# A change to a kernel

A Trainium2 kernel in Tile. Each change is traced through the code before it is run; then its result is given, and at the end why.

## The inputs

From the reference program:

~~~python
D_MODEL = 1024
BATCH = 1
SEQ = 512
DEPTH = 2
RET_HEADS = 4
RET_DK = 128
RET_DV = 128
FOX_HEADS = 8
FOX_DH = 64
D_FF = 2816
CHUNK = 128
Q_BLOCK = 128
ROPE_BASE = 10000.0
EPS = 1e-6
RET_QK = RET_HEADS * RET_DK
RET_V = RET_HEADS * RET_DV
FOX_W = FOX_HEADS * FOX_DH
IN_SPLITS = (RET_QK, RET_QK, RET_V, RET_V, FOX_W, FOX_W, FOX_W, FOX_HEADS, D_MODEL, D_MODEL)
IN_COLS = sum(IN_SPLITS)
kernel_name = "hybrid_retention_forgetting_attention_macaron"
_drawn_inputs = setup_inputs
def setup_inputs(seed: int = 0) -> dict:
    key = jax.random.key(seed)
    ks = jax.random.split(key, 16)
    f32 = jnp.float32
    def nrm(k, shape, fan_in):
        return jax.random.normal(k, shape, f32) * (fan_in ** -0.5)
    def gain(k, shape):
        return 1.0 + 0.02 * jax.random.normal(k, shape, f32)
    return {
        "x": jax.random.normal(ks[0], (BATCH, SEQ, D_MODEL), f32),
        "norm_ffn1": gain(ks[1], (DEPTH, D_MODEL)),
        "w_ffn1_in": nrm(ks[2], (DEPTH, D_MODEL, 2 * D_FF), D_MODEL),
        "w_ffn1_out": nrm(ks[3], (DEPTH, D_FF, D_MODEL), D_FF),
        "norm_mix": gain(ks[4], (DEPTH, D_MODEL)),
        "w_in": nrm(ks[5], (DEPTH, D_MODEL, IN_COLS), D_MODEL),
        "b_forget": jax.random.uniform(ks[6], (DEPTH, FOX_HEADS), f32, minval=1.0, maxval=4.0),
        "ret_norm": gain(ks[7], (DEPTH, RET_V)),
        "w_o_ret": nrm(ks[8], (DEPTH, RET_V, D_MODEL), RET_V),
        "w_o_fox": nrm(ks[9], (DEPTH, FOX_W, D_MODEL), FOX_W),
        "w_out": nrm(ks[10], (DEPTH, D_MODEL, D_MODEL), D_MODEL),
        "norm_ffn2": gain(ks[11], (DEPTH, D_MODEL)),
        "w_ffn2_in": nrm(ks[12], (DEPTH, D_MODEL, 2 * D_FF), D_MODEL),
        "w_ffn2_out": nrm(ks[13], (DEPTH, D_FF, D_MODEL), D_FF),
        "norm_final": gain(ks[14], (D_MODEL,)),
    }
def setup_inputs(seed=0):
    import zlib
    import numpy as np
    out = dict(_drawn_inputs(seed))
    spreads = {}
    factors = {'norm_ffn1': 3.833,
     'norm_mix': 2.747,
     'ret_norm': 6.456,
     'norm_ffn2': 5.226,
     'norm_final': 2.872}
    for name, (base, spread) in spreads.items():
        noise = np.random.default_rng([zlib.crc32(name.encode()), seed]).standard_normal(out[name].shape)
        drawn = base * np.exp(spread * noise) if base else spread * noise
        out[name] = __import__('jax').numpy.asarray(drawn.astype(out[name].dtype))
    for name, factor in factors.items():
        out[name] = (out[name] * factor).astype(out[name].dtype)
    return out
~~~

## The kernel

This version passes the check below. Lines that stand in the diff are not repeated here, as marked.

~~~python
from contextlib import ExitStack
import concourse.bass as bass
from concourse import mybir
from concourse._compat import with_exitstack
F32 = mybir.dt.float32
FR = mybir.dt.float32r
AF = mybir.ActivationFunctionType
ALU = mybir.AluOpType
AX = mybir.AxisListType
PSUM = bass.MemoryType.PSUM
DRAM = bass.MemoryType.DRAM
P = 128
T = 512
D = 1024
KD = D // P
TB = T // P
DEPTH = 2
DFF = 2816
NFF = DFF // P
FF_PARTS = ((0, 12), (12, 10))
RH = 4
FH = 8
FD = 64
EPS = 1e-6
NEG = -1e30
# ... lines 26 to 33 stand in the diff
    tc,
    x,
    norm_ffn1,
    w_ffn1_in,
    w_ffn1_out,
    norm_mix,
    w_in,
    b_forget,
    ret_norm,
    w_o_ret,
    w_o_fox,
    w_out,
    norm_ffn2,
    w_ffn2_in,
    w_ffn2_out,
    norm_final,
    c_cos,
# ... lines 51 to 57 stand in the diff
    nc = tc.nc
# ... lines 59 to 78 stand in the diff
    load(ident, c_ident)
    NV = 6 * KD + DEPTH * 4
    gvec = const.tile([P, P], F32, name="gvec")
    G.memset(gvec, 0.0)
    load(gvec[0:DEPTH * KD], norm_ffn1.rearrange("l (m p) -> (l m) p", p=P))
    gcol = const.tile([P, P], F32, name="gcol")
    ones = const.tile([P, P], F32, name="ones")
# ... lines 86 to 92 stand in the diff
        c = (n * DEPTH + l) * KD + m
        return gcol[:, c:c + 1]
    def rgain(l, h):
# ... lines 96 to 102 stand in the diff
        for n, v in ((1, norm_mix), (2, norm_ffn2)):
            load(
                gvec[n * DEPTH * KD:(n + 1) * DEPTH * KD, :],
                v.rearrange("l (m p) -> (l m) p", p=P),
# ... lines 107 to 118 stand in the diff
        S.copy(hi, src)
        (lo_eng or V).tensor_tensor(out=lo, in0=src, in1=hi.bitcast(F32), op=ALU.subtract)
    def rows(w, r0, r1, c0, c1):
        return w[r0:r1, c0:c1].rearrange("(k p) c -> p k c", p=P)
    def halves(nm, dims, idx):
        n = dims[0] * dims[1]
        res = []
        for i, a in enumerate(idx):
            h = wp.tile([P, 1024], FR, tag="wH", bufs=WB, name=f"wH_{nm}{i}")
            lo = wp.tile([P, 1024], FR, tag="wL", bufs=WB, name=f"wL_{nm}{i}")
            h3, l3 = (
                x[:, 0:n].rearrange("p (k c) -> p k c", k=dims[0]) for x in (h, lo)
            )
            split(a, h3, l3)
            res.append((h3, l3))
        return res
    def staged(nm, parts, nk, nc_):
        w = wp.tile([P, 2048], F32, tag="wst", bufs=2, name=f"wst_{nm}")
        w = w[:, 0:nk * nc_].rearrange("p (k c) -> p k c", k=nk)
        for ks, cs, src in parts:
            load(w[:, ks, cs], src)
        return w
    ALL = slice(None)
    def pair(nm, parts, nk=KD):
        w = staged(nm, parts, nk, 2 * P)
        return halves(nm, (nk, P), [w[:, :, j * P:(j + 1) * P] for j in range(2)])
    def cols2(w, c, r0=0, r1=D):
        return [(ALL, ALL, rows(w, r0, r1, c, c + 2 * P))]
    def mm3(o, wh, wl, mh, ml, first, last):
        PE.matmul(o, wh, mh, start=first, stop=False)
        PE.matmul(o, wh, ml, start=False, stop=False)
        PE.matmul(o, wl, mh, start=False, stop=last)
    def proj(o, w, mvH, mvL, k0=0, nk=KD, first=True, last=True):
        h, lo = w
        for k in range(nk):
            mm3(
                o, h[:, k0 + k], lo[:, k0 + k], mvH[k], mvL[k],
                first and k == 0, last and k == nk - 1,
            )
    def proj_tok(o, b, w, k0, nk, last_k, mvH, mvL):
        h, lo = w
        bs = slice(b * P, (b + 1) * P)
        for k in range(nk):
            kk = k0 + k
            PE.matmul(o, mvH[kk][:, bs], h[:, k], start=kk == 0, stop=False)
            PE.matmul(o, mvH[kk][:, bs], lo[:, k], start=False, stop=False)
            PE.matmul(o, mvL[kk][:, bs], h[:, k], start=False, stop=kk == last_k)
# ... lines 166 to 197 stand in the diff
    def rpow(sums, count, nm):
        n = sums.shape[1]
        ms, r = small([P, n], f"ms{nm}"), small([P, n], f"rs{nm}")
        V.tensor_scalar(
            out=ms, in0=sums, scalar1=1.0 / count, scalar2=EPS, op0=ALU.mult, op1=ALU.add
        )
        G.tensor_tensor(out=r, in0=ms, in1=mhalf[:, 0:n], op=ALU.pow)
# ... lines 205 to 211 stand in the diff
            c = (f0 + j) * P
            if j == 0 and first:
                cha, chb = first
            else:
                cha = pair(f"{nm}a{f0 + j}", cols2(w, c))
                chb = None
            sil = []
# ... lines 219 to 239 stand in the diff
        return uH, uL
    def lazy_stats():
        got = []
        def R():
            if not got:
                got.append(stats()[1])
            return got[0]
        return R
    def ffn(l, which, w_i, w_o, nxt, first=None):
        R = lazy_stats()
        for pi, (f0, nf) in enumerate(FF_PARTS):
            uH, uL = ffn_in(R, w_i[l], f0, nf, f"f{which}{l}", first if pi == 0 else None)
            if first and pi == 0:
# ... lines 253 to 259 stand in the diff
                        f"o{which}{l}_{f0}_{m0}_{q}",
                        cols2(w_o[l], m0 * P, r0, r0 + half * P), half,
                    )
                    for jj in range(2):
                        u0 = q * half
                        proj(
                            os_[jj], ch[jj], uH[u0:u0 + half], uL[u0:u0 + half],
                            nk=half, first=q == 0, last=q == 1,
                        )
                for jj in range(2):
                    m = m0 + jj
                    V.scalar_tensor_tensor(
                        out=xs[m], in0=os_[jj], scalar=0.5, in1=xs[m],
                        op0=ALU.mult, op1=ALU.add,
                    )
                    if pi == 1:
                        prep(nxt[0], nxt[1], m)
    def ffn_last(l, w_i, w_o):
        R = lazy_stats()
        xt = []
# ... lines 280 to 294 stand in the diff
                        )
                    S.copy(xt[b][n], o)
        def add(b, n, o, c0=0, c1=T):
            xv = xt[b][n][:, c0:c1]
            V.scalar_tensor_tensor(
                out=xv, in0=o, scalar=0.5, in1=xv, op0=ALU.mult, op1=ALU.add
            )
            return xv
        f0, nf = FF_PARTS[0]
# ... lines 304 to 310 stand in the diff
                w = staged(nm, [(ALL, ALL, rows(w_o[l], r0, r0 + 4 * P, n * T, (n + 1) * T))], 4, T)
                for i, wh in enumerate(halves(nm, (2, T), [w[:, 0:2], w[:, 2:4]])):
                    for b in range(TB):
                        proj_tok(os_[b], b, wh, k0 + 2 * i, 2, nf - 1, uH, uL)
            for b in range(TB):
                add(b, n, os_[b])
        f0, nf = FF_PARTS[1]
        uH, uL = ffn_in(R, w_i[l], f0, nf, f"f2{l}")
        wl = [[], []]
        for n in range(2):
            for k0 in range(0, nf, 4):
                nk = min(4, nf - k0)
                r0 = (f0 + k0) * P
                w = staged(
                    f"oz_{n}_{k0}",
# ... lines 326 to 342 stand in the diff
        def finish(b, cols):
            s1 = small([P, 1], "s1")
            V.tensor_reduce(out=s1, in_=ss[b][:, 0:cols], op=ALU.add, axis=AX.X)
            r1 = rpow(s1, D, "f")
            for n in range(2):
                if n == 0:
                    S.activation(xt[b][n], xt[b][n], AF.Copy, scale=r1)
                else:
                    V.tensor_scalar(
                        out=xt[b][n], in0=xt[b][n], scalar1=r1, scalar2=None, op0=ALU.mult
                    )
                load(out[0, b * P:(b + 1) * P, n * T:(n + 1) * T], xt[b][n])
        for b in range(TB - 1):
            out_block(b, 0)
        for b in range(TB - 1):
            out_block(b, 1, col=1)
            finish(b, 2)
        b = TB - 1
        out_block(b, 0)
        out_block(b, 1, 0, T // 2, col=1)
        out_block(b, 1, T // 2, T, col=2)
        finish(b, 3)
# ... lines 365 to 449 stand in the diff
                got.extend(pair(
                    f"fqk{l}{p}",
                    [(ALL, slice(0, P), rows(w, 0, D, C_FQ + p * P, C_FQ + (p + 1) * P)),
                     (ALL, slice(P, 2 * P), rows(w, 0, D, C_FK + p * P, C_FK + (p + 1) * P))],
# ... lines 454 to 537 stand in the diff
                if jj == 0:
                    c0 = (C_GR, C_GF)[gi]
# ... lines 540 to 546 stand in the diff
        rqks = {}
        sgs = {}
        yH, yL = [None] * RH, [None] * RH
        def rqk(h):
            got = []
# ... lines 552 to 558 stand in the diff
                CR, SR = rot
                if n == 0:
                    got.extend(pair(
                        f"rqk{l}{h}",
                        [(ALL, slice(0, P), rows(w, 0, D, C_RQ + h * P, C_RQ + (h + 1) * P)),
                         (ALL, slice(P, 2 * P), rows(w, 0, D, C_RK + h * P, C_RK + (h + 1) * P))],
# ... lines 565 to 576 stand in the diff
        def rgate(h0):
            got = []
            def one(jj):
                if jj == 0:
# ... lines 581 to 626 stand in the diff
            done = 0
            for i, f in enumerate(main):
                f()
                upto = (i + 1) * len(fill) // len(main)
# ... lines 631 to 650 stand in the diff
                 (slice(4, 8), ALL, rows(w_o_fox[l], 0, 4 * P, m * P, (m + 2) * P))],
# ... lines 652 to 700 stand in the diff
        V.tensor_copy(xs[m], o)
    class Pieces:
        def __init__(self, got, i):
            self.got, self.i = got, i
        def __getitem__(self, at):
            return self.got[at[1]][self.i]
    first = [[(Pieces(g, 0), Pieces(g, 1)) for g in gg] for gg in first]
    for l in range(DEPTH):
        ffn(l, 1, w_ffn1_in, w_ffn1_out, (1, l), first if l == 0 else None)
        mix(l)
        if l + 1 < DEPTH:
            ffn(l, 2, w_ffn2_in, w_ffn2_out, (0, l + 1))
        else:
            ffn_last(l, w_ffn2_in, w_ffn2_out)
def _tables():
    import numpy as np
    f = np.float32
    half = P // 2
    inv = np.power(f(10000.0), -np.arange(0, P, 2, dtype=f) / f(P)).astype(f)
    ang = (np.arange(T, dtype=f)[:, None] * inv[None, :]).astype(f)
    cos, sin = np.cos(ang).astype(f).T, np.sin(ang).astype(f).T
    c_cos = np.concatenate([cos, cos], 0)
    c_sin = np.concatenate([sin, -sin], 0)
    lg = np.log1p(-np.exp2(-5.0 - np.arange(RH)))
    diff = np.arange(T)[None, :] - np.arange(P)[:, None]
    dec = np.where(diff >= 0, np.exp(lg[:, None, None] * np.maximum(diff, 0)), 0.0) * P ** -0.5
    i = np.arange(P)
    return {
        "c_cos": np.ascontiguousarray(c_cos, dtype=f),
# ... lines 730 to 749 stand in the diff
        a = np.ascontiguousarray(inputs[name] if name in inputs else tables[name])
        arrays[f"in_{name}"] = a
        args.append(
            nc.dram_tensor(f"in_{name}", a.shape, mybir.dt.from_np(a.dtype), kind="ExternalInput").ap()
        )
    o = nc.dram_tensor("out_0", (1, T, D), F32, kind="ExternalOutput").ap()
    with tile.TileContext(nc) as tc:
        trunk(tc, *args, o)
    r = run_bass_kernel_spmd(nc, [arrays], core_ids=[0])
    return r.results[0]["out_0"]
~~~

## The check

Each version is built for the chip and then run in the instruction-level simulator with its race detector on. The run must end, and the outputs must be finite and agree with the reference within bounds. A version can fail by a data race, a semaphore race, a deadlock, NaN or inf, wrong values, a read of memory that it has not written, or a refusal by the build. The simulator fills memory that was never written with NaN and refuses most reads of bytes that still belong to an earlier tile. Tile gives a tile its slot at its first write; tiles of one tag take their slots in the order in which the code first writes them, while other ready work may be reordered; a deadlock over slots is found when the kernel is built. The race detector takes semaphore waits and drains, with what follows from them, as order. Queue order serves between TensorE's matmuls and transposes, except in the row-tile case below; on another engine it does not order a compute instruction's write after an earlier compute instruction's read, whatever the distance. It also counts as data races, when nothing orders them, two engines on one PSUM bank and 32-partition quadrant, reads included; two matmuls from different row tiles of one tiling mode into one bank and quadrant; and two Pool instructions in which different Q7 cores both read or both write the same 16 partitions, the cores being counted from each operand's start partition. A wait on an engine's compute instruction covers its earlier compute instructions. Most reads of SBUF or PSUM bytes last written under another tensor's name are refused, padding included.

## Change 1, to the kernel above

~~~diff
--- before.py
+++ after.py
@@ -26,8 +26,8 @@
 C_RQ, C_RK, C_RV, C_RG = 0, 512, 1024, 1536
 C_FQ, C_FK, C_FV, C_FF = 2048, 2560, 3072, 3584
 C_GR, C_GF = 3592, 4616
-NS = 78
-WB = 3
+SLOTS = {"x": 8, "xh": 16, "v": 8, "o": 8, "g": 8, "r": 3, "qk": 8, "a": 8, "t": 5}
+WB = 4
 @with_exitstack
 def trunk(
     ctx: ExitStack,
@@ -51,7 +51,6 @@
     c_sin,
     c_decay,
     c_mask,
-    c_tri,
     c_ident,
     out,
 ):
@@ -59,20 +58,23 @@
     V, S, G, PE = nc.vector, nc.scalar, nc.gpsimd, nc.tensor
     const = ctx.enter_context(tc.tile_pool(name="const", bufs=1))
     wp = ctx.enter_context(tc.tile_pool(name="wp", bufs=1))
-    sp = ctx.enter_context(tc.tile_pool(name="sp", bufs=NS))
+    sp = ctx.enter_context(tc.tile_pool(name="sp", bufs=1))
     tp = ctx.enter_context(tc.tile_pool(name="tp", bufs=2))
     dp = ctx.enter_context(tc.tile_pool(name="dp", bufs=2, space=DRAM))
     ps = ctx.enter_context(tc.tile_pool(name="ps", bufs=1, space=PSUM))
-    def st(name, dt=F32):
-        return sp.tile([P, T], dt, tag="s", name=name)
-    def blocks(name, dt=F32):
-        return st(name, dt).rearrange("p (b t) -> p b t", b=TB)
+    def st(tag, name, dt=F32):
+        return sp.tile([P, T], dt, tag=tag, bufs=SLOTS[tag], name=name)
+    def wide(name, dt=F32):
+        return sp.tile([P, 10 * P], dt, tag="wide", bufs=4, name=name)
+    def wide_pair(name):
+        t = wide(name, FR)
+        return t[:, 0:T], t[:, T:2 * T]
     def small(shape, name, dt=F32, bufs=2):
         return tp.tile(shape, dt, tag=name, bufs=bufs, name=name)
     def pst(tag, bufs, name):
         return ps.tile([P, T], F32, tag=tag, bufs=bufs, name=name)
-    def acc(name):
-        return pst("acc", 4, name)
+    def acc(name, other=False):
+        return pst("lg", 2, name) if other else pst("acc", 3, name)
     def load(dst, src):
         nc.sync.dma_start(dst, src)
     ident = const.tile([P, P], F32, name="ident")
@@ -86,7 +88,6 @@
     G.memset(ones, 1.0)
     mhalf = const.tile([P, TB], F32, name="mhalf")
     G.memset(mhalf, -0.5)
-    tri = const.tile([P, P], F32, name="tri")
     identR = const.tile([P, P], FR, name="identR")
     maskR = const.tile([P, P], FR, name="maskR")
     def gain(n, l, m):
@@ -96,7 +97,7 @@
         c = 6 * KD + l * 4 + h
         return gcol[:, c:c + 1]
     def gains(a, b):
-        o = pst("pt", 1, "gT")
+        o = pst("pt", 2, "gT")
         PE.transpose(o[:, 0:P], gvec, ident)
         V.tensor_copy(gcol[:, a:b], o[:, a:b])
     def rest_of_constants():
@@ -107,12 +108,11 @@
             )
         load(gvec[6 * KD:NV, :], ret_norm.rearrange("l (m p) -> (l m) p", p=P))
         gains(DEPTH * KD, NV)
-        load(tri, c_tri)
-        m32 = st("m32")
+        m32 = st("t", "m32")
         load(m32[:, 0:P], c_mask)
         S.copy(maskR, m32[:, 0:P])
         S.copy(identR, ident)
-    xs = [st(f"x{m}") for m in range(KD)]
+    xs = [st("x", f"x{m}") for m in range(KD)]
     xH, xL = [None] * KD, [None] * KD
     sqa = [None]
     def split(src, hi, lo, lo_eng=None):
@@ -166,32 +166,34 @@
     def prep(n, l, m, src=None):
         g = gain(n, l, m)
         src = xs[m] if src is None else src
-        xH[m], xL[m] = st(f"xH{m}", FR), st(f"xL{m}", FR)
+        xH[m], xL[m] = st("xh", f"xH{m}", FR), st("xh", f"xL{m}", FR)
         S.activation(xH[m], src, AF.Copy, scale=g)
         V.scalar_tensor_tensor(
             out=xL[m], in0=src, scalar=g, in1=xH[m].bitcast(F32),
             op0=ALU.mult, op1=ALU.subtract,
         )
-        sq = st(f"sq{m}")
+        sq = st("a", f"sq{m}")
         S.activation(sq, src, AF.Square)
         if m == 0:
             sqa[0] = sq
         else:
             G.tensor_tensor(out=sqa[0], in0=sqa[0], in1=sq, op=ALU.add)
     def to_dram(cols, n, nm):
-        o = pst("pt", 1, f"{nm}T")
+        o = pst("pt", 2, f"{nm}T")
         PE.transpose(o[0:n, 0:P], cols, ident)
         sb = small([P, P], "rowsT")
         V.tensor_copy(sb[0:n], o[0:n, 0:P])
         d = dp.tile([n, P], F32, tag=f"d{n}", name=f"{nm}_d")
         load(d, sb[0:n])
         return d
-    def bcast(d, r, nm):
-        t = st(nm)
-        load(t, d[r:r + TB].rearrange("(o b) t -> o (b t)", o=1).to_broadcast([P, T]))
+    def bcast(row, tag, nm):
+        t = st(tag, nm)
+        load(t, row.to_broadcast([P, T]))
         return t
-    def rstd(src, count, nm):
-        o = pst("sm", 1, f"{nm}s")
+    def flat(d):
+        return d.rearrange("(o b) t -> o (b t)", o=1)
+    def rstd(src, count, nm, tag="po", bufs=1):
+        o = pst(tag, bufs, f"{nm}s")
         for b in range(TB):
             PE.matmul(o[:, b:b + 1], src[:, b * P:(b + 1) * P], ones[:, 0:1], start=True, stop=True)
         return rpow(o[:, 0:TB], count, nm)
@@ -205,7 +207,12 @@
         return r
     def stats():
         rtok = rstd(sqa[0], D, "x")
-        return rtok, bcast(to_dram(rtok, TB, "r"), 0, "R")
+        return rtok, bcast(flat(to_dram(rtok, TB, "r")), "r", "R")
+    def u_pair(i):
+        if i < 4:
+            return wide_pair(f"u{i}")
+        tag = "o" if i < 8 else "v"
+        return st(tag, f"uH{i}", FR), st(tag, f"uL{i}", FR)
     def ffn_in(R, w, f0, nf, nm, first=None):
         uH, uL = [], []
         for j in range(0, nf, 2):
@@ -219,21 +226,20 @@
             for jj in range(2):
                 o = acc("pa")
                 proj(o, cha[jj], xH, xL)
-                t = st("t1")
+                t = st("t", "t1")
                 V.tensor_tensor(out=t, in0=o, in1=R(), op=ALU.mult)
-                s = st("sil")
+                s = st("a", "sil")
                 S.activation(s, t, AF.Silu)
                 sil.append(s)
             chb = chb or pair(f"{nm}b{f0 + j}", cols2(w, DFF + c))
             for jj in range(2):
-                o = acc("pb")
+                o = acc("pb", True)
                 proj(o, chb[jj], xH, xL)
-                t = st("t2")
+                t = st("t", "t2")
                 V.tensor_tensor(out=t, in0=o, in1=R(), op=ALU.mult)
-                u = st("u")
+                u = st("t", "u")
                 G.tensor_tensor(out=u, in0=t, in1=sil[jj], op=ALU.mult)
-                h = st(f"uH{j + jj}", FR)
-                lo = st(f"uL{j + jj}", FR)
+                h, lo = u_pair(j + jj)
                 split(u, h, lo, G)
                 uH.append(h)
                 uL.append(lo)
@@ -253,7 +259,7 @@
                 rest_of_constants()
             half = nf // 2
             for m0 in range(0, KD, 2):
-                os_ = [acc("po"), acc("po")]
+                os_ = [acc("po", m0 % 4 == 2) for _ in range(2)]
                 for q in range(2):
                     r0 = (f0 + q * half) * P
                     ch = pair(
@@ -280,15 +286,15 @@
         gf = []
         def turn():
             for n in range(2):
-                g = st(f"gf{n}")
+                g = st("r", f"gf{n}")
                 load(
                     g, norm_final[n * T:(n + 1) * T].rearrange("(o d) -> o d", o=1).to_broadcast([P, T])
                 )
                 gf.append(g)
             for b in range(TB):
-                xt.append([st(f"xt{b}{n}") for n in range(2)])
+                xt.append([st("g", f"xt{b}{n}") for n in range(2)])
                 for n in range(2):
-                    o = pst("lg", 2, "xtp")
+                    o = pst("pt", 2, "xtp")
                     for m in range(4):
                         PE.transpose(
                             o[:, m * P:(m + 1) * P], xs[n * 4 + m][:, b * P:(b + 1) * P], ident
@@ -304,7 +310,7 @@
         uH, uL = ffn_in(R, w_i[l], f0, nf, f"f2{l}")
         turn()
         for n in range(2):
-            os_ = [acc(f"po{b}") for b in range(TB)]
+            os_ = [acc(f"po{b}", b % 2 == n) for b in range(TB)]
             for k0 in range(0, nf, 4):
                 r0 = (f0 + k0) * P
                 nm = f"ol_{f0}_{n}_{k0}"
@@ -326,17 +332,19 @@
                     [(ALL, ALL, rows(w_o[l], r0, r0 + nk * P, n * T, (n + 1) * T))], nk, T,
                 )
                 for k in range(nk):
-                    hi, lo = st("ozH", FR), st("ozL", FR)
+                    i = k0 + k
+                    tag = (("x", "qk", "v"), ("xh", "xh", "a"))[n][i // 4]
+                    hi, lo = st(tag, "ozH", FR), st(tag, "ozL", FR)
                     split(w[:, k], hi, lo)
                     wl[n].append((hi, lo))
         ss = [small([P, 4], f"ss{b}", bufs=1) for b in range(TB)]
         def out_block(b, n, c0=0, c1=T, col=0):
-            o = acc(f"pz{b}{n}")
+            o = acc(f"pz{b}{n}", b % 2 == n)
             for k in range(nf):
                 h, lo = (x.unsqueeze(1)[:, :, c0:c1] for x in wl[n][k])
                 proj_tok(o[:, 0:c1 - c0], b, (h, lo), k, 1, nf - 1, uH, uL)
             xv = add(b, n, o[:, 0:c1 - c0], c0, c1)
-            sq = st("sqf")
+            sq = st("a", "sqf")
             S.activation(sq[:, c0:c1], xv, AF.Square, accum_out=ss[b][:, col:col + 1])
             eng = G if b < TB - 1 else V
             eng.tensor_tensor(out=xv, in0=xv, in1=gf[n][:, c0:c1], op=ALU.mult)
@@ -365,85 +373,65 @@
     def mix(l):
         w = w_in[l]
         rtok = rstd(sqa[0], D, "x")
+        R = bcast(flat(to_dram(rtok, TB, "r")), "r", "R")
         def vproj(c0, nm):
-            os_ = []
             vH, vL = [], []
-            def part(q):
-                if q == 0:
-                    os_.extend(acc(f"pv{b}") for b in range(TB))
-                r0 = q * T
-                n = f"{nm}{l}{q}"
-                wt = staged(n, [(ALL, ALL, rows(w, r0, r0 + T, c0, c0 + T))], 4, T)
-                for i, wh in enumerate(halves(n, (2, T), [wt[:, 0:2], wt[:, 2:4]])):
-                    for b in range(TB):
-                        proj_tok(os_[b], b, wh, q * 4 + 2 * i, 2, KD - 1, xH, xL)
-                if q == 1:
-                    for b in range(TB):
-                        h, lo = st("vH", FR), st("vL", FR)
-                        S.activation(h, os_[b], AF.Copy, scale=rtok[:, b:b + 1])
-                        V.scalar_tensor_tensor(
-                            out=lo, in0=os_[b], scalar=rtok[:, b:b + 1], in1=h.bitcast(F32),
-                            op0=ALU.mult, op1=ALU.subtract,
-                        )
-                        vH.append(h)
-                        vL.append(lo)
-            return vH, vL, [lambda: part(0), lambda: part(1)]
+            ws = []
+            def part(b):
+                if b == 0:
+                    for q in range(2):
+                        r0 = q * T
+                        n = f"{nm}{l}{q}"
+                        wt = staged(n, [(ALL, ALL, rows(w, r0, r0 + T, c0, c0 + T))], 4, T)
+                        ws.extend(halves(n, (2, T), [wt[:, 0:2], wt[:, 2:4]]))
+                o = acc("pv")
+                for i, wh in enumerate(ws):
+                    proj_tok(o, b, wh, 2 * i, 2, KD - 1, xH, xL)
+                h, lo = st("v", "vH", FR), st("v", "vL", FR)
+                S.activation(h, o, AF.Copy, scale=rtok[:, b:b + 1])
+                V.scalar_tensor_tensor(
+                    out=lo, in0=o, scalar=rtok[:, b:b + 1], in1=h.bitcast(F32),
+                    op0=ALU.mult, op1=ALU.subtract,
+                )
+                vH.append(h)
+                vL.append(lo)
+            return vH, vL, [lambda b=b: part(b) for b in range(TB)]
         wf = small([P, KD, FH], "wf")
         load(wf, rows(w, 0, D, C_FF, C_FF + FH))
-        wfH, wfL = small([P, KD, FH], "wfH", FR), small([P, KD, FH], "wfL", FR)
-        split(wf, wfH, wfL)
-        bf = small([P, FH], "bf")
-        load(bf, b_forget[l:l + 1, :].to_broadcast([P, FH]))
-        of = pst("sm", 1, "of")
-        for b in range(TB):
-            bs = slice(b * P, (b + 1) * P)
-            o = of[:, b * FH:(b + 1) * FH]
-            for k in range(KD):
-                PE.matmul(o, xH[k][:, bs], wfH[:, k], start=k == 0, stop=False)
-                PE.matmul(o, xH[k][:, bs], wfL[:, k], start=False, stop=False)
-                PE.matmul(o, xL[k][:, bs], wfH[:, k], start=False, stop=k == KD - 1)
+        bf = small([FH, 1], "bf")
+        load(bf, b_forget[l].rearrange("(h o) -> h o", o=1))
+        ws = []
+        for q in range(2):
+            t = st("a", "wfs", FR)
+            G.memset(t.bitcast(F32), 0.0)
+            t = t.rearrange("p (k c) -> p k c", k=4)
+            split(wf[:, 4 * q:4 * q + 4], t[:, :, 0:FH], t[:, :, 32:32 + FH])
+            ws.append(t)
+        of = pst("po", 1, "of")
+        for k in range(KD):
+            wk = ws[k // 4][:, k % 4]
+            PE.matmul(of, wk, xH[k], start=k == 0, stop=False)
+            PE.matmul(of, wk, xL[k], start=False, stop=k == KD - 1)
         fvH, fvL, fv_units = vproj(C_FV, "fv")
-        R = bcast(to_dram(rtok, TB, "r"), 0, "R")
         for f in fv_units:
             f()
-        z = small([P, TB, FH], "z")
-        V.tensor_tensor(
-            out=z, in0=of[:, 0:TB * FH].rearrange("p (b h) -> p b h", b=TB),
-            in1=rtok.unsqueeze(2).to_broadcast([P, TB, FH]), op=ALU.mult,
-        )
-        V.tensor_tensor(
-            out=z, in0=z, in1=bf.unsqueeze(1).to_broadcast([P, TB, FH]), op=ALU.add
-        )
-        nz = small([P, TB, FH], "nz")
-        V.tensor_scalar(out=nz, in0=z, scalar1=-1.0, scalar2=None, op0=ALU.mult)
-        V.tensor_tensor(out=nz, in0=nz, in1=z, op=ALU.min)
-        ez = small([P, TB, FH], "ez")
-        S.activation(ez, nz, AF.Exp)
-        lz = small([P, TB, FH], "lz")
-        S.activation(lz, ez, AF.Ln, bias=1.0)
-        logf = small([P, TB, FH], "logf")
-        V.tensor_scalar(out=logf, in0=z, scalar1=0.0, scalar2=None, op0=ALU.min)
-        V.tensor_tensor(out=logf, in0=logf, in1=lz, op=ALU.subtract)
-        oc = pst("sm", 1, "oc")
-        for b in range(TB):
-            for b2 in range(b + 1):
-                PE.matmul(
-                    oc[:, b * FH:(b + 1) * FH], tri if b2 == b else ones, logf[:, b2],
-                    start=b2 == 0, stop=b2 == b,
-                )
-        ctok = small([P, FH, TB], "ctok")
-        V.tensor_scalar(
-            out=ctok.rearrange("p h b -> p b h"),
-            in0=oc[:, 0:TB * FH].rearrange("p (b h) -> p b h", b=TB),
-            scalar1=-1.0, scalar2=None, op0=ALU.mult,
-        )
-        cd = to_dram(ctok.rearrange("p h b -> p (h b)"), FH * TB, "c")
-        def fm(o, nm, mul):
-            t = st(nm)
-            V.tensor_tensor(out=t, in0=o, in1=mul, op=ALU.mult)
-            return t
+        z = st("t", "z")[0:FH]
+        V.tensor_copy(z, of[32:32 + FH])
+        V.tensor_tensor(out=z, in0=of[0:FH], in1=z, op=ALU.add)
+        V.tensor_tensor(out=z, in0=z, in1=R[0:FH], op=ALU.mult)
+        V.tensor_scalar(out=z, in0=z, scalar1=bf, scalar2=None, op0=ALU.add)
+        lz = st("t", "lz")[0:FH]
+        V.scalar_tensor_tensor(out=lz, in0=z, scalar=-1.0, in1=z, op0=ALU.mult, op1=ALU.min)
+        S.activation(lz, lz, AF.Exp)
+        S.activation(lz, lz, AF.Ln, bias=1.0)
+        V.scalar_tensor_tensor(out=z, in0=z, scalar=0.0, in1=lz, op0=ALU.min, op1=ALU.subtract)
+        one = st("a", "one")[0:FH]
+        G.memset(one, 1.0)
+        V.tensor_tensor_scan(lz, one, z, 0.0, ALU.mult, ALU.subtract)
+        cd = dp.tile([FH, T], F32, tag="dc", name="c_d")
+        load(cd, lz)
         oH, oL = [None] * 4, [None] * 4
-        qk = {}
+        qs, ks = {}, {}
         def fqk(p):
             got = []
             def fq():
@@ -454,84 +442,82 @@
                 ))
                 o = acc("pq")
                 proj(o, got[0], xH, xL)
-                q = st("qt")
+                q = st("t", "qt")
                 V.scalar_tensor_tensor(
                     out=q, in0=o, scalar=FD ** -0.5, in1=R, op0=ALU.mult, op1=ALU.mult
                 )
-                qs = []
                 for hh in range(2):
-                    qq = st(f"q{hh}", FR)
+                    qq = st("qk", f"q{hh}", FR)
                     a, b = slice(hh * 64, hh * 64 + 64), slice(64 - hh * 64, 128 - hh * 64)
                     S.copy(qq[a], q[a])
                     G.tensor_tensor(out=qq[b], in0=q[a], in1=qq[a].bitcast(F32), op=ALU.subtract)
-                    qs.append(qq)
-                qk[p] = [qs]
+                    qs[2 * p + hh] = qq
             def fk():
                 o = acc("pk")
                 proj(o, got[1], xH, xL)
                 for hh in range(2):
                     a = slice(hh * 64, hh * 64 + 64)
-                    kd = st(f"kd{hh}")
+                    kd = st("t", f"kd{hh}")
                     for b in (slice(0, 64), slice(64, 128)):
                         V.tensor_tensor(out=kd[b], in0=o[a], in1=R[a], op=ALU.mult)
-                    k1, k2 = st(f"k1{hh}", FR), st(f"k2{hh}", FR)
+                    k1, k2 = st("qk", f"k1{hh}", FR), st("qk", f"k2{hh}", FR)
                     split(kd, k1, k2, G)
-                    qk[p].append((k1, k2))
+                    ks[2 * p + hh] = (k1, k2)
             return [fq, fk]
-        def attend(p):
-            env = {}
-            def begin():
-                env["neg"] = [bcast(cd, (2 * p + hh) * TB, f"neg{hh}") for hh in range(2)]
-                env["tok"] = blocks("otok")
-            def block(i, hh):
-                h = 2 * p + hh
-                n = (i + 1) * P
-                ts_ = slice(i * P, (i + 1) * P)
-                q = qk[p][0][hh]
-                k1, k2 = qk[p][1 + hh]
-                lg = pst("lg", 2, "lg")
-                PE.matmul(lg[:, :n], q[:, ts_], k1[:, :n], start=True, stop=False)
-                PE.matmul(lg[:, :n], q[:, ts_], k2[:, :n], start=False, stop=False)
-                PE.matmul(lg[:, ts_], identR, maskR, start=False, stop=True)
-                lgs = st("lgs")
-                mn = small([P, 1], "mn", bufs=4)
-                V.tensor_tensor_reduce(
-                    out=lgs[:, :n], in0=lg[:, :n], in1=env["neg"][hh][:, :n], op0=ALU.add,
-                    op1=ALU.min, scale=-1.0, scalar=3.0e38, accum_out=mn,
-                )
-                pr = st("pr")
-                ls = small([P, 1], "ls", bufs=4)
-                S.activation(pr[:, :n], lgs[:, :n], AF.Exp, bias=mn, scale=-1.0, accum_out=ls)
-                rl = small([P, 1], "rl", bufs=4)
-                V.reciprocal(rl, ls)
-                pt = pst("pt", 1, "ptr")
-                for j in range(i + 1):
-                    js = slice(j * P, (j + 1) * P)
-                    PE.transpose(pt[:, js], pr[:, js], ident)
-                pH, pL = st("pH", FR), st("pL", FR)
-                split(pt[:, :n], pH[:, :n], pL[:, :n])
-                po = pst("sm", 1, "pov")
-                vs = slice(h * FD, (h + 1) * FD)
-                for j in range(i + 1):
-                    js = slice(j * P, (j + 1) * P)
-                    PE.matmul(po[:, :FD], pH[:, js], fvH[j][:, vs], start=j == 0, stop=False)
-                    PE.matmul(po[:, :FD], pH[:, js], fvL[j][:, vs], start=False, stop=False)
-                    PE.matmul(po[:, :FD], pL[:, js], fvH[j][:, vs], start=False, stop=j == i)
-                S.activation(
-                    env["tok"][:, i, hh * FD:(hh + 1) * FD], po[:, :FD], AF.Copy, scale=rl
-                )
-            def end():
-                pt = pst("pt", 1, "oT")
-                for i in range(TB):
-                    PE.transpose(pt[:, i * P:(i + 1) * P], env["tok"][:, i], ident)
-                oH[p], oL[p] = st("oH", FR), st("oL", FR)
-                split(pt, oH[p], oL[p])
-            units = [lambda i=i, hh=hh: block(i, hh) for i in range(TB) for hh in range(2)]
-            first, last = units[0], units[-1]
-            units[0] = lambda: (begin(), first())
-            units[-1] = lambda: (last(), end())
-            return units
+        soft, pos = {}, {}
+        last_exp = []
+        def probs(h, i):
+            if i == 0:
+                soft[h] = (wide(f"pr{h}"), bcast(cd[h:h + 1], "a", f"neg{h}"))
+            pr, neg = soft[h]
+            k1, k2 = ks[h]
+            n = (i + 1) * P
+            ts_ = slice(i * P, n)
+            lg = pst("lg", 2, "lg")
+            PE.matmul(lg[:, :n], qs[h][:, ts_], k1[:, :n], start=True, stop=False)
+            PE.matmul(lg[:, :n], qs[h][:, ts_], k2[:, :n], start=False, stop=False)
+            PE.matmul(lg[:, ts_], identR, maskR, start=False, stop=True)
+            o0 = i * (i + 1) // 2 * P
+            e = pr[:, o0:o0 + n]
+            mn = small([P, 1], "mn", bufs=4)
+            V.tensor_tensor_reduce(
+                out=e, in0=lg[:, :n], in1=neg[:, :n], op0=ALU.add,
+                op1=ALU.min, scale=-1.0, scalar=3.0e38, accum_out=mn,
+            )
+            ls = small([P, 1], "ls", bufs=4)
+            ins = S.activation(e, e, AF.Exp, bias=mn, scale=-1.0, accum_out=ls)
+            last_exp[:] = [ins.ins]
+            rl = small([P, 1], "rl", bufs=4)
+            V.reciprocal(rl, ls)
+            V.tensor_scalar(out=e, in0=e, scalar1=rl, scalar2=None, op0=ALU.mult)
+        def weigh(h, j):
+            p, hh = h // 2, h % 2
+            pr = soft[h][0]
+            n = T - j * P
+            pt = pst("pt", 2, "ptr")
+            for i in range(j, TB):
+                o0 = (i * (i + 1) // 2 + j) * P
+                PE.transpose(pt[:, (i - j) * P:(i - j + 1) * P], pr[:, o0:o0 + P], ident)
+            pH, pL = st("a", "pH", FR), st("a", "pL", FR)
+            split(pt[:, :n], pH[:, :n], pL[:, :n])
+            if j == 0:
+                pos[h] = pst("po", 1, "po")
+            po = pos[h]
+            vs = slice(p * P, (p + 1) * P)
+            mm3(
+                po[:, j * P:], fvH[j][:, vs], fvL[j][:, vs], pH[:, :n], pL[:, :n],
+                j == 0, j == TB - 1,
+            )
+            if j == TB - 1:
+                if hh == 0:
+                    oH[p], oL[p] = st("o", "oH", FR), st("o", "oL", FR)
+                r = slice(hh * 64, hh * 64 + 64)
+                split(po[r], oH[p][r], oL[p][r])
         gates = {}
+        def gated(o, tag, nm):
+            t = st(tag, nm)
+            V.tensor_tensor(out=t, in0=o, in1=R, op=ALU.mult)
+            return t
         def gate(gi, m0):
             got = []
             def one(jj):
@@ -540,7 +526,7 @@
                     got.extend(pair(f"g{l}{gi}{m0}", cols2(w, c0 + m0 * P)))
                 o = acc("pg")
                 proj(o, got[jj], xH, xL)
-                gates[gi, m0 + jj] = fm(o, "gt", R)
+                gates[gi, m0 + jj] = gated(o, "g", "gt")
             return [lambda: one(0), lambda: one(1)]
         rvH, rvL, rv_units = vproj(C_RV, "rv")
         rot = []
@@ -552,7 +538,7 @@
             def one(n):
                 if not rot:
                     for nm, src in (("CR", c_cos), ("SR", c_sin)):
-                        t = st(nm)
+                        t = st("r", nm)
                         load(t, src)
                         G.tensor_tensor(out=t, in0=t, in1=R, op=ALU.mult)
                         rot.append(t)
@@ -565,12 +551,12 @@
                     ))
                 o = acc("prq")
                 proj(o, got[n], xH, xL)
-                a, bb = st("ra"), st("rb")
+                a, bb = st("t", "ra"), st("t", "rb")
                 V.tensor_tensor(out=a, in0=o, in1=CR, op=ALU.mult)
                 V.tensor_tensor(out=bb[0:64], in0=o[64:128], in1=SR[64:128], op=ALU.mult)
                 V.tensor_tensor(out=bb[64:128], in0=o[0:64], in1=SR[0:64], op=ALU.mult)
                 G.tensor_tensor(out=a, in0=a, in1=bb, op=ALU.add)
-                hi, lo = st("rqH", FR), st("rqL", FR)
+                hi, lo = st("qk", "rqH", FR), st("qk", "rqL", FR)
                 split(a, hi, lo, G)
                 rqks[h, n] = (hi, lo)
             return [lambda: one(0), lambda: one(1)]
@@ -581,46 +567,45 @@
                     got.extend(pair(f"rg{l}{h0}", cols2(w, C_RG + h0 * P)))
                 o = acc("prg")
                 proj(o, got[jj], xH, xL)
-                sgs[h0 + jj] = fm(o, "sg", R)
+                sgs[h0 + jj] = gated(o, "g", "sg")
             return [lambda: one(0), lambda: one(1)]
+        last_silu = []
         def retain(h):
-            env = {"s": []}
+            env = {}
             def score(j):
                 if j == 0:
-                    env["dec"] = st("dec")
+                    env["dec"] = st("a", "dec")
                     load(env["dec"], c_decay[:, h])
+                    env["ro"] = pst("po", 1, "ro")
                 (qH, qL), (kH, kL) = rqks[h, 0], rqks[h, 1]
                 js = slice(j * P, (j + 1) * P)
                 n = T - j * P
                 sc = pst("lg", 2, "sc")
                 mm3(sc[:, :n], kH[:, js], kL[:, js], qH[:, j * P:], qL[:, j * P:], True, True)
-                s = st("s")
+                s = st("a", "s")
                 V.tensor_tensor(out=s[:, :n], in0=sc[:, :n], in1=env["dec"][:, :n], op=ALU.mult)
-                hi, lo = st("sH", FR), st("sL", FR)
-                split(s[:, :n], hi[:, :n], lo[:, :n], G)
-                env["s"].append((hi, lo))
+                sH, sL = st("a", "sH", FR), st("a", "sL", FR)
+                split(s[:, :n], sH[:, :n], sL[:, :n], G)
+                es = slice(h * P, (h + 1) * P)
+                mm3(
+                    env["ro"][:, j * P:], rvH[j][:, es], rvL[j][:, es], sH[:, :n], sL[:, :n],
+                    j == 0, j == TB - 1,
+                )
             def post():
-                ro = pst("pt", 1, "ro")
-                es = slice(h * P, (h + 1) * P)
-                for j in range(TB):
-                    n = T - j * P
-                    sH, sL = env["s"][j]
-                    mm3(
-                        ro[:, j * P:], rvH[j][:, es], rvL[j][:, es], sH[:, :n], sL[:, :n],
-                        j == 0, j == TB - 1,
-                    )
-                osb = st("osb")
-                S.copy(osb, ro)
-                sq = st("rsq")
+                osb = st("a", "osb")
+                S.copy(osb, env["ro"])
+                sq = st("a", "rsq")
                 S.activation(sq, osb, AF.Square)
-                rb = bcast(to_dram(rstd(sq, P, "h"), TB, "rr"), 0, "rb")
+                rb = bcast(flat(to_dram(rstd(sq, P, "h", "pt", 2), TB, "rr")), "a", "rb")
                 V.scalar_tensor_tensor(
                     out=osb, in0=osb, scalar=rgain(l, h), in1=rb, op0=ALU.mult, op1=ALU.mult
                 )
                 sg = sgs[h]
-                S.activation(sg, sg, AF.Silu)
+                with tc.issue_after(last_exp[0]):
+                    ins = S.activation(sg, sg, AF.Silu)
+                last_silu[:] = [ins.ins]
                 G.tensor_tensor(out=osb, in0=osb, in1=sg, op=ALU.mult)
-                yH[h], yL[h] = st("yH", FR), st("yL", FR)
+                yH[h], yL[h] = wide_pair(f"y{h}")
                 split(osb, yH[h], yL[h], G)
             return [lambda j=j: score(j) for j in range(TB)] + [post]
         def interleave(main, fill):
@@ -631,20 +616,34 @@
                 while done < upto:
                     fill[done]()
                     done += 1
+        def step(h):
+            res = []
+            for i in range(TB):
+                if h < FH:
+                    res.append(lambda i=i: probs(h, i))
+                if h > 0:
+                    res.append(lambda i=i: weigh(h - 1, i))
+            return res
         for f in fqk(0):
             f()
-        interleave(attend(0), fqk(1) + gate(0, 0))
-        interleave(attend(1), fqk(2) + gate(0, 2))
-        interleave(attend(2), fqk(3) + gate(0, 4))
-        interleave(attend(3), rv_units + rqk(0) + rgate(0))
-        interleave(retain(0), rqk(1) + gate(0, 6))
-        interleave(retain(1), rqk(2) + rgate(2))
+        interleave(step(0) + step(1), fqk(1) + rgate(0))
+        interleave(step(2) + step(3), fqk(2) + rgate(2))
+        interleave(step(4) + step(5), fqk(3) + gate(0, 0))
+        interleave(step(6) + step(7), gate(0, 2) + rqk(0))
+        interleave(step(8), rv_units)
+        interleave(retain(0), rqk(1))
+        interleave(retain(1), rqk(2))
         interleave(retain(2), rqk(3))
-        interleave(retain(3), [])
+        interleave(retain(3), gate(1, 0) + gate(1, 2))
         mH, mL = [], []
+        def m_pair(m):
+            if m < 4:
+                return st("v", f"mH{m}", FR), st("v", f"mL{m}", FR)
+            return st("qk", f"mH{m}", FR), st("qk", f"mL{m}", FR)
         for m in range(0, KD, 2):
-            for f in gate(1, m):
-                f()
+            if m >= 4:
+                for f in gate(0, m) + gate(1, m):
+                    f()
             ch = pair(
                 f"wo{l}{m}",
                 [(slice(0, 4), ALL, rows(w_o_ret[l], 0, 4 * P, m * P, (m + 2) * P)),
@@ -652,49 +651,51 @@
             )
             for jj in range(2):
                 g0, g1 = gates[0, m + jj], gates[1, m + jj]
-                S.activation(g0, g0, AF.Sigmoid)
-                S.activation(g1, g1, AF.Sigmoid)
-                o1 = acc("pyf")
+                with tc.issue_after(last_silu[0]):
+                    S.activation(g0, g0, AF.Sigmoid)
+                    S.activation(g1, g1, AF.Sigmoid)
+                o1 = acc("pyf", True)
                 proj(o1, ch[jj], oH, oL, k0=4, nk=4)
                 V.tensor_tensor(out=g1, in0=o1, in1=g1, op=ALU.mult)
-                o2 = acc("pyr")
+                o2 = acc("pyr", True)
                 proj(o2, ch[jj], yH, yL, nk=4)
                 V.tensor_tensor(out=g0, in0=o2, in1=g0, op=ALU.mult)
                 G.tensor_tensor(out=g0, in0=g0, in1=g1, op=ALU.add)
-                hi, lo = st(f"mH{m + jj}", FR), st(f"mL{m + jj}", FR)
+                hi, lo = m_pair(m + jj)
                 split(g0, hi, lo, G)
                 mH.append(hi)
                 mL.append(lo)
         for m in range(0, KD, 2):
             ch = pair(f"wo2{l}{m}", cols2(w_out[l], m * P))
             for jj in range(2):
-                o = acc("pw")
+                o = acc("pw", m % 4 == 2)
                 proj(o, ch[jj], mH, mL)
                 V.tensor_tensor(out=xs[m + jj], in0=o, in1=xs[m + jj], op=ALU.add)
                 prep(2, l, m + jj)
     first = [([], []), ([], [])]
     def first_weights(q):
         for which in range(2):
-            t = st("w0")
+            t = st("o", "w0")
             c = which * DFF
             load(
                 t.rearrange("p (k c) -> p k c", k=2),
                 rows(w_ffn1_in[0], 2 * q * P, (2 * q + 2) * P, c, c + 2 * P),
             )
-            hi, lo = st("w0H", FR), st("w0L", FR)
+            tag = ("v", "qk")[which]
+            hi, lo = st(tag, "w0H", FR), st(tag, "w0L", FR)
             split(t, hi, lo)
             for k in range(2):
                 for jj in range(2):
                     s = slice((2 * k + jj) * P, (2 * k + jj + 1) * P)
                     first[which][jj].append((hi[:, s], lo[:, s]))
     for m in range(KD):
-        xi = blocks("xi")
+        xi = st("g", "xi").rearrange("p (b t) -> p b t", b=TB)
         load(xi, x[0, :, m * P:(m + 1) * P].rearrange("(b p) c -> p b c", p=P))
         if m == 0:
             gains(0, DEPTH * KD)
         if m % 2 == 0:
             first_weights(m // 2)
-        o = pst("acc" if m % 2 else "lg", 4 if m % 2 else 2, "xT")
+        o = pst("pt", 2, "xT") if m % 2 else pst("lg", 2, "xT")
         for b in range(TB):
             PE.transpose(o[:, b * P:(b + 1) * P], xi[:, b], ident)
         prep(0, 0, m, o)
@@ -730,20 +731,21 @@
         "c_sin": np.ascontiguousarray(c_sin, dtype=f),
         "c_decay": np.ascontiguousarray(dec.transpose(1, 0, 2), dtype=f),
         "c_mask": np.where(i[None, :] <= i[:, None], 0.0, NEG).astype(f),
-        "c_tri": (i[:, None] <= i[None, :]).astype(f),
         "c_ident": np.eye(P, dtype=f),
     }
 _INS = [
     "x", "norm_ffn1", "w_ffn1_in", "w_ffn1_out", "norm_mix", "w_in", "b_forget", "ret_norm",
     "w_o_ret", "w_o_fox", "w_out", "norm_ffn2", "w_ffn2_in", "w_ffn2_out", "norm_final",
 ]
-_CONSTS = ["c_cos", "c_sin", "c_decay", "c_mask", "c_tri", "c_ident"]
+_CONSTS = ["c_cos", "c_sin", "c_decay", "c_mask", "c_ident"]
 def kernel(**inputs):
     import numpy as np
     import concourse.bacc as bacc
     import concourse.tile as tile
     from concourse.bass_utils import run_bass_kernel_spmd
-    nc = bacc.Bacc("TRN2", target_bir_lowering=False, num_devices=1)
+    nc = bacc.Bacc(
+        "TRN2", target_bir_lowering=False, num_devices=1, dynamic_dma_scratch_size=1024
+    )
     tables = _tables()
     arrays, args = {}, []
     for name in _INS + _CONSTS:
~~~

### Trace

1. The hunks, in order:
   - Constants: `NS` goes, `SLOTS` gives per-tag slots, `WB` becomes 4.
   - Pools: `sp` tags x/xh/v/o/g/r/qk/a/t plus `wide`; PSUM `acc` 3, `lg` 2, `pt` 2, `po` 1.
   - `tri` removed, `prep` and `bcast` retagged, `rstd` on `po` or `pt`.
   - FFN: `u_pair`, alternating accumulators; `ffn_last` moves weights into x/qk/v/xh/a.
   - `mix`: `vproj` per token block; forget gate feature-major with a scan; `probs`/`weigh` replace `attend`; `retain` accumulates in `po`; `issue_after` edges; new interleaves; `m_pair`.
   - Head: `w0` tiles in o/v/qk; scratch size 1024; `c_tri` dropped.

2. PSUM: 3 + 2 + 2 + 1 = 8 banks, exactly the eight of the chip. The old `sm` tag has no printed use left.

3. SBUF in bytes per partition. `SLOTS` sums to 8+16+8+8+8+3+8+8+5 = 72, times 2048 = 147456. `wide` is 4 × 5120 = 20480. `wp` is 16384 + 16384 + 16384 = 49152. Six 512-byte constants and `mhalf` give about 3104. Small tiles: rowsT 1024, wf 512, the mn/ls/rl trio 384, ms/rs 384, s1/ss/bf about 256, so 2560. The total is about 222752. The partition has 229376; less the 1024 scratch leaves about 228,200. The margin is about 5,400. With 16 KiB scratch it would not fit, but the constructor argument reduces that. The printed DMAs go through `nc.sync`, which needs no Pool descriptor ring.

4. `qk`, 8 slots. `fqk(0)` writes 6 tiles. Main has 12 units and fill 4, so fills come after indices 2, 5, 8, 11. After index 2, `fq` takes slots 7 and 8. After index 5, head 0 has finished `probs(0,3)` and frees 3, leaving q of head 1, its k pair and two new q's: 5 live. `fk` needs 4, a total of 9. Is that a deadlock? The ninth, `k2` of head 3, waits for `probs(1,3)`, traced later. `probs(1,1..3)` take only `lg`, `wide` and small tiles, and read head 1's tiles, all written. Nothing before `probs(1,3)` writes another qk tile or reads the blocked one. Ready work may pass it, so the slot frees.

5. Middle trip, step(2)+step(3): 16 main units, fills after 3, 7, 11, 15. `fq(2)` makes 8 live; `fk(2)` again wants a ninth, freed by `probs(3,3)`. Same shape, no loop. Last: `rqk(0)` fills after 11 and 15, adding 4 tiles to head 7's 3. In `retain(0)` `rqk(1)` brings at most 6; `rqk(2)` meets the freed head 0 tiles.

6. `v`, 8 slots: fvH/fvL hold all. In `interleave(step(8), rv_units)` `weigh(7,0)` comes before rv part 0, and `weigh(7, j)` is the last reader of `fvH[j]`. Each rv block thus takes the pair just freed. `ws` holds all four wH/wL buffers; no `pair` is called inside step(8), so `WB = 4` suffices.

7. `g`, 8 slots: sg0..3, gates(0,0..3) make 8. Under `retain(3)` fills come after units 1, 2, 3, 4; the first three take sg0..sg2, the fourth comes after `post`, which frees sg3. In the m loop the first four channels free 8 before m=4 and m=6 take 4 each.

8. `r`: R, CR, SR are 3; `ffn_last` has R plus two `gf`. `o`: four oH/oL pairs, or u4..u7. `wide`: pr tiles rotate, then y0..y3, then u0..u3, each free before the next set. `po`: `rstd`'s tile, `of`, then each `pos[h]`, then each `ro`, one live at a time in code order. `a`: neg, pH/pL, or dec/s/sH/sL/osb/rsq/rb, all transient except neg and dec; sqa survives only to `rstd`.

9. `ffn_last`: n=0 takes x (8), qk (8), v (4); part 1's u8,u9 hold the other 4 of v. `turn()` transposes `xs` before, so x is free. n=1 takes xh 16, free after the second `ffn_in`, and 4 of `a`, leaving 4 for `sqf`.

10. Forget gate. Weight columns 0:8 hold the high part, 32:40 the low, the rest zero by memset. `of[0:8]` plus `of[32:40]` is the whole product. All 128 columns of each `wk` are written. The first copy moves PSUM partition 32 to SBUF 0; each later two-input op has both at 0. lz = min(-z, z), Exp, Ln(1+·), then min(z,0) − lz: log-sigmoid. The scan is 1·state − z, the negated cumulative sum the bias needs. `cd` row h is the [1, 512] row `bcast` expands.

11. Is the memset through `t.bitcast(F32)` of an FR tile legal as a matmul operand's producer? Zeros are exact in any rounding, and hi/lo are then written as FR. Whether the builder insists that every producer of a float32r operand write that dtype, the Trainium skill does not say. An open risk, with no printed line against it.

12. `probs`: offsets o0 = 0, 128, 384, 768, lengths 128..512, ending at 1280, the whole wide tile. `weigh(h, j)` reads (i(i+1)/2 + j)·128: for j=1, 256, 512, 896, all within written rows i=1..3. `weigh(h-1, ·)` runs after all four probs of h−1. Normalisation is applied once, by `rl`, to `e`.

13. PV accumulation: `start` only at j=0 over the full 512 columns; later j write `po[:, j*P:]`. The Trainium skill's PSUM page says `first_mm` clears the whole bank's bits, so a foreign group inside this bank would hurt; none is, since `po` has one slot and its own bank. The output is 128 features of a pair, of which rows `hh*64` are taken: right. `retain`'s `ro` has the same form, with `sc` in another bank.

14. Bank sharing of S and V in `split(po[r], ...)`: V reads `hi`, which S wrote, so the two reads are ordered. `vproj` is alike.

15. `issue_after(last_exp[0])`: Silus come after probs(7,3), traced earlier; Sigmoids after the last Silu. Neither Exp nor Silu needs a slot that a later Sigmoid frees. No cycle. Both lists are filled before use.

16. Weighing: slots, banks, bytes and algebra close. The riskiest access is the ninth qk tile, closed by `probs(1, i)` needing no qk slot. What remains is build legality of the bitcast memset and the small scratch. The forecast is a pass, with a refusal by the build as the main alternative.

Verdict before the run: it passes the check (chance of passing: 73 in 100).

### Result

The version passed the check.

## Why change 1 passed

A near version deadlocked:

~~~text
DeadlockException: Deadlock detected!
Tile wH_fqk000_2762 (needed by I-2764, InstTensorCopy from kernel.py::119) is waiting for a slot of tag 'wH' of pool 'wp' (bufs=4); all of that tag's slots are held by wH_fv000_2668, wH_fv001_2672, wH_fv010_2678, wH_fv011_2682.
Tile wst_rg00_3090 (needed by I-3091, InstDMACopy from kernel.py::79) is waiting for a slot of tag 'wst' of pool 'wp' (bufs=2); all of that tag's slots are held by wst_fqk00_2759, wst_fqk01_2936.
If the tiles on a line above must be live at the same time, raise bufs= for their tag or give some of them another tag.
  line 758, in kernel: with tile.TileContext(nc) as tc:
~~~

From that version to this one:

~~~diff
--- before.py
+++ after.py
@@ -414,5 +414,5 @@
             PE.matmul(of, wk, xL[k], start=False, stop=k == KD - 1)
         fvH, fvL, fv_units = vproj(C_FV, "fv")
-        for f in fv_units[0:2]:
+        for f in fv_units:
             f()
         z = st("t", "z")[0:FH]
@@ -625,5 +625,5 @@
                     res.append(lambda i=i: weigh(h - 1, i))
             return res
-        for f in fqk(0) + fv_units[2:]:
+        for f in fqk(0):
             f()
         interleave(step(0) + step(1), fqk(1) + rgate(0))
~~~

The tightest new hold is `ws` in `vproj`. At `b == 0` it takes two `wH`/`wL` tiles for each of two `q`, so all `WB = 4` slots of both tags. It keeps them until `part(3)`, because every `part(b)` reads all of `ws`. What keeps this right is `for f in fv_units:` standing before `for f in fqk(0):`. All four readers come before the next `pair`, and each takes an `acc` slot and two `v` slots, which earlier work frees.

The near version ran `fv_units[0:2]` there and put `fv_units[2:]` behind `fqk(0)`. Its message shows `wH_fqk000_2762` waiting, with all four slots held by the `wH_fv0...` tiles. Those wait for parts 2 and 3. The message does not name what stops these parts. Likely it is `acc`: `pq` and `pk` come before the third `pv` in that tag's order, and `pq` needs the blocked weights. Staged `wst_fqk00_2759` cannot drain and `wst_fqk01_2936` is behind it, so `wst_rg00_3090` waits too.

The deciding rule is the check's: tiles of one tag are first written in code order. `rv_units` has the same hold, protected because `step(8)` contains only `weigh` units and calls no `pair`.

The trace in hindsight. No step reached the tightest place: step 6 counted the hold of `ws` for the rv units only, and the fv units before `fqk(0)` were never tested. Step 16 named the ninth qk tile as riskiest; its account holds, but the near version's run shows a deadlock at `ws`.

Step 5 is false in "adding 4 tiles to head 7's 3". After index 11 `rqk(0)` adds 2 to those 3, making 5; its second 2 come after index 15, when `probs(7,3)` at index 14 has been traced, leaving 4 live.

The recount confirms 72 slots, 222752 bytes and a margin of about 5,400. The pass settles step 11's doubt about the builder and step 16's about the small scratch for build and simulator; on a chip, not run.

To carry over. When a change makes a helper split into units keep its staged weights over all units, compare the held tiles with `bufs` and check that no unit of another helper asking for that tag stands before the last unit, at every place the helper is used.
